# A change to a kernel

A Trainium2 kernel in Tile for eight cores. Each change is traced through the code before it is run; then its result is given, and at the end why.

## The inputs

From the reference program:

~~~python
D_MODEL = 1024
BATCH = 1
SEQ = 128
DEPTH = 1
DEC_BATCH = 1
DEC_SEQ = 512
PAST_LEN = 256
GRID_W = 64
CONV_WIDTH = 512
CONV_K = 3
NA_HEADS = 8
NA_HEAD_DIM = 64
NA_WIDTH = NA_HEADS * NA_HEAD_DIM
WIN_H = 8
WIN_W = 16
COL_BLOCK = 16
COL_BAND = 32
PEER_HEADS = 8
PEER_KEY_DIM = 256
N_KEYS = 128
N_EXPERTS = N_KEYS * N_KEYS
PEER_TOPK = 16
PEER_BLOCK = 128
LN_EPS = 1e-5
NEG_INF = -1e30
ALPHA = (2 * DEPTH) ** 0.25
BETA = (8 * DEPTH) ** -0.25
IN_COLS = 3 * CONV_WIDTH + 3 * NA_WIDTH + 2 * D_MODEL
IN_SPLITS = (CONV_WIDTH, 2 * CONV_WIDTH, 3 * CONV_WIDTH,
             3 * CONV_WIDTH + NA_WIDTH, 3 * CONV_WIDTH + 2 * NA_WIDTH,
             3 * CONV_WIDTH + 3 * NA_WIDTH, 3 * CONV_WIDTH + 3 * NA_WIDTH + D_MODEL)
kernel_name = "hybrid_flow_shortconv_natten_peer_step"
_drawn_inputs = setup_float32
def setup_float32(seed: int = 0) -> dict:
    key = jax.random.key(0)
    ks = jax.random.split(key, 24)
    def nrm(k, shape, s):
        return jax.random.normal(k, shape, jnp.float32) * s
    cache_shape = (DEC_BATCH, DEPTH, PAST_LEN, NA_HEADS, NA_HEAD_DIM)
    return {
        'x_prompt': nrm(ks[0], (BATCH, SEQ, D_MODEL), 1.0),
        'x_sample': nrm(ks[1], (DEC_BATCH, DEC_SEQ, D_MODEL), 1.0),
        'cache_k': nrm(ks[2], cache_shape, 1.0),
        'cache_v': nrm(ks[3], cache_shape, 1.0),
        'c': nrm(ks[4], (DEC_BATCH, D_MODEL), 1.0),
        'c_ctx': nrm(ks[5], (D_MODEL,), 1.0),
        'w_ada': nrm(ks[6], (DEPTH, D_MODEL, 6 * D_MODEL), 0.5 * D_MODEL ** -0.5),
        'b_ada': nrm(ks[7], (DEPTH, 6 * D_MODEL), 0.02),
        'w_in': nrm(ks[8], (DEPTH, D_MODEL, IN_COLS), D_MODEL ** -0.5),
        'conv_w': nrm(ks[9], (DEPTH, CONV_K, CONV_WIDTH), CONV_K ** -0.5),
        'w_conv_out': nrm(ks[10], (DEPTH, CONV_WIDTH, D_MODEL), CONV_WIDTH ** -0.5),
        'w_na_out': nrm(ks[11], (DEPTH, NA_WIDTH, D_MODEL), NA_WIDTH ** -0.5),
        'rpb': nrm(ks[12], (DEPTH, NA_HEADS, 2 * WIN_H - 1, 2 * WIN_W - 1), 0.1),
        'w_o': nrm(ks[13], (DEPTH, D_MODEL, D_MODEL), BETA * D_MODEL ** -0.5),
        'ln1_g': 1.0 + nrm(ks[14], (DEPTH, D_MODEL), 0.02),
        'ln1_b': nrm(ks[15], (DEPTH, D_MODEL), 0.02),
        'w_query': nrm(ks[16], (DEPTH, D_MODEL, PEER_HEADS * PEER_KEY_DIM), D_MODEL ** -0.5),
        'sub_keys': nrm(ks[17], (DEPTH, PEER_HEADS, 2, N_KEYS, PEER_KEY_DIM // 2), (PEER_KEY_DIM // 2) ** -0.5),
        'expert_u': nrm(ks[18], (DEPTH, N_EXPERTS, D_MODEL), D_MODEL ** -0.5),
        'expert_v': nrm(ks[19], (DEPTH, N_EXPERTS, D_MODEL), BETA),
        'ln2_g': 1.0 + nrm(ks[20], (DEPTH, D_MODEL), 0.02),
        'ln2_b': nrm(ks[21], (DEPTH, D_MODEL), 0.02),
    }
def setup_float32(seed=0):
    import zlib
    import numpy as np
    out = dict(_drawn_inputs(seed))
    spreads = {}
    factors = {'cache_k': 7.762, 'cache_v': 6.773, 'rpb': 64.0, 'ln2_g': 8.702, 'ln2_b': 8.108}
    for name, (base, spread) in spreads.items():
        noise = np.random.default_rng([zlib.crc32(name.encode()), seed]).standard_normal(out[name].shape)
        drawn = base * np.exp(spread * noise) if base else spread * noise
        out[name] = __import__('jax').numpy.asarray(drawn.astype(out[name].dtype))
    for name, factor in factors.items():
        out[name] = (out[name] * factor).astype(out[name].dtype)
    return out
def setup_inputs():
    return {k: jnp.asarray(v).astype(jnp.bfloat16) for k, v in setup_float32(0).items()}
~~~

## The kernel

This version passes the check below. Parts that the changes do not touch are left out, as marked.

~~~python
import numpy as np
import ml_dtypes
import concourse.bass as bass
import concourse.tile as tile
from concourse import mybir
BF = mybir.dt.bfloat16
F32 = mybir.dt.float32
U32 = mybir.dt.uint32
OP = mybir.AluOpType
AF = mybir.ActivationFunctionType
AX = mybir.AxisListType
GROUPS = [list(range(8))]
TG = [(0, 32), (32, 80)]
ALPHA = 2.0 ** 0.25
EPS = 1e-5
NEG = -1e30
def input_shard_spec():
    c8 = ("core_a", "core_b", "hbm")
    return {
        "w_ada": (None, None, c8),
        "b_ada": (None, c8),
        "conv_w": (None, None, c8),
# ... lines 23 to 32 left out
def _window_mask():
    qc = np.arange(64)[:, None]
    kc = np.arange(64)[None, :]
    cs = np.clip(qc - 8, 0, 48)
    inw = (kc >= cs) & (kc < cs + 16)
    m = np.where(inw, 0.0, NEG)
    m = m[::-1]
    return np.concatenate([m, m], 0).astype(ml_dtypes.bfloat16)
def kernel(tc, ins, outs):
    nc = tc.nc
    V, S, G, PE, SY = nc.vector, nc.scalar, nc.gpsimd, nc.tensor, nc.sync
# ... lines 44 to 47 left out
    sel_d = nc.inline_tensor(np.tile(np.eye(16), (8, 1)).astype(ml_dtypes.bfloat16))
    rpb_d = nc.dram_tensor("rpb_scratch", (15, 128), BF)
    x_p, x_s = ins["x_prompt"][0], ins["x_sample"][0]
    def exchange(out, src, pattern, kind):
        with tc.collective(replica_groups=GROUPS, shared_outs=[out], sems=1) as cc:
            (recv,) = cc.sems
            inc = cc.remote_dma_broadcast_einops(out, src, remote_sem=recv, **{kind: pattern})
            cc.wait_inc(recv, inc, acquire=[out])
    from contextlib import ExitStack
    with ExitStack() as ctx:
        ctx.enter_context(nc.allow_low_precision(reason="bf16 operands"))
        W = ctx.enter_context(tc.sbuf_pool(name="W", bufs=1))
        psA = ctx.enter_context(tc.psum_pool(name="psA", bufs=2))
        psT = ctx.enter_context(tc.psum_pool(name="psT", bufs=2))
        psG = ctx.enter_context(tc.psum_pool(name="psG", bufs=1))
        def pa():
            return psA.tile([128, 2, 512], F32, tag="A", name="pa")
        def pt(shape, dt=F32):
            return psT.tile(shape, dt, tag="t", name="pt")
        UN = ctx.enter_context(tc.sbuf_pool(name="UN", bufs=6))
        T1 = ctx.enter_context(tc.sbuf_pool(name="T1", bufs=1))
        T2 = ctx.enter_context(tc.sbuf_pool(name="T2", bufs=2))
        ph1 = ExitStack()
        E1 = ph1.enter_context(tc.sbuf_pool(name="E1", bufs=1))
        def after(inst, prev):
            tc.add_manual_dep(inst.ins, prev.ins.name, mybir.DependencyInfo(mybir.DependencyClass.Sync, mybir.DependencyReason.DATA), reason="order loads")
        def order(inst, prev):
            tc.add_manual_dep(inst.ins, prev.ins.name, mybir.DependencyInfo(mybir.DependencyClass.NoSync, mybir.DependencyReason.DATA), reason="issue order")
        gated = []
        tail = {}
        def on(key, inst):
            if key in tail:
                order(inst, tail[key])
            tail[key] = inst
            return inst
        def run(insts):
            on("pe", insts[0])
            tail["pe"] = insts[-1]
        def dv(inst):
            return on("dve", inst)
        def ac(inst):
            return on("act", inst)
        warm = W.tile([128, 1], F32, name="warm")
        V.memset(warm[:], 0.0)
        S.activation(warm[:], warm[:], AF.Tanh)
        cin = E1.tile([128, 2, 8], BF, name="cin")
        SY.dma_start(out=cin[:, 0, :], in_=ins["c_ctx"][:].rearrange("(p k) -> p k", k=8))
        S.dma_start(out=cin[:, 1, :], in_=ins["c"][0].rearrange("(p k) -> p k", k=8))
        wada = E1.tile([128, 8, 768], BF, tag="big16", name="wada")
# ... lines 97 to 100 left out
        rp = E1.tile([15, 128], BF, name="rp")
        V.memset(rp[:], 0.0)
        S.dma_start(out=rp[:, 48:79], in_=ins["rpb"][0, 0])
        bada = E1.tile([1, 768], BF, name="bada")
        SY.dma_start(out=bada[:], in_=ins["b_ada"][:, :])
        S.dma_start(out=rpb_d[:, :], in_=rp[:])
        ident = W.tile([128, 128], BF, name="ident")
        SY.dma_start(out=ident[:], in_=ident_d[:, :])
        xn_ = E1.tile([128, 5, 1024], BF, tag="big10", name="xnat")
        SY.dma_start(out=xn_[:, 0, :], in_=x_p[:, :])
# ... lines 111 to 113 left out
        bias = E1.tile([128, 16, 64], BF, name="bias")
        V.memset(bias[:], 0.0)
        flip = E1.tile([128, 128], BF, name="flip")
        skew = bass.AP(rpb_d, 0, [[1, 64], [128, 15], [1, 64]])
        mask = E1.tile([128, 64], BF, name="mask")
        prm = E1.tile([32, 128], BF, name="prm")
        prc = E1.tile([3, 128], BF, name="prc")
        V.memset(prc[:], 0.0)
        kc_n = E1.tile([128, 2, 64], BF, name="kcn")
        vc_n = E1.tile([128, 2, 64], BF, name="vcn")
        win = E1.tile([128, 8, 5, 128], BF, name="win")
# ... lines 125 to 134 left out
        gated.append(SY.dma_start(out=kc_n[:], in_=ins["cache_k"][0, 0, :, 0, :].rearrange("(c p) d -> p c d", p=128)))
        gated.append(SY.dma_start(out=vc_n[:], in_=ins["cache_v"][0, 0, :, 0, :].rearrange("(c p) d -> p c d", p=128)))
        gated.append(SY.dma_start(out=prc[:, 64:128], in_=ins["conv_w"][0]))
        for n, nm in enumerate(["ln1_g", "ln1_b", "ln2_g", "ln2_b"]):
            gated.append(SY.dma_start(out=prm[8 * n:8 * n + 8, :], in_=ins[nm][0].rearrange("(n p) -> n p", p=128)))
        gated.append(SY.dma_start(out=win[:, :, 3, :], in_=wv[:, :, bass.ds(pid * 128 + 3072, 128)]))
        gated.append(SY.dma_start(out=win[:, :, 4, :], in_=wv[:, :, bass.ds(pid * 128 + 4096, 128)]))
        wcn = E1.tile([128, 8, 128], BF, name="wcn")
        gated.append(SY.dma_start(out=wcn[0:64], in_=ins["w_na_out"][0].rearrange("(r p) c -> p r c", p=64)))
        gated.append(SY.dma_start(out=wcn[64:128], in_=ins["w_conv_out"][0].rearrange("(r p) c -> p r c", p=64)))
        wo = E1.tile([128, 8, 1024], BF, tag="big16", name="wo")
        wo_v = ins["w_o"][0].rearrange("(k p) c -> p k c", p=128)
        woloads = [SY.dma_start(out=wo[:, q, :], in_=wo_v[:, q, :]) for q in range(4)]
        xo = E1.tile([80, 1024], BF, name="xo")
        gated.append(SY.dma_start(out=xo[0:16, :], in_=x_p[bass.ds(pid * 16, 16), :]))
# ... lines 150 to 152 left out
        sk = E1.tile([128, 2, 128], BF, name="sk")
        wq = E1.tile([128, 8, 256], BF, name="wq")
        skload = SY.dma_start(out=sk[:], in_=ins["sub_keys"][0, 0].rearrange("h k d -> k h d"))
        SY.dma_start(out=wq[:], in_=ins["w_query"][0].rearrange("(k p) c -> p k c", p=128))
        sel = W.tile([128, 16], BF, name="sel")
        SY.dma_start(out=sel[:], in_=sel_d[:, :])
        UT = W.tile([128, 8, 2048], BF, name="UT")
        uloads = []
        un_tiles = []
        for q in range(16):
            un = UN.tile([128, 1024], BF, tag="un", name="un")
# ... lines 164 to 167 left out
        ones2 = W.tile([1, 2], BF, name="ones2")
        V.memset(ones2[:], 1.0)
        onesb = W.tile([128, 128], BF, name="onesb")
        V.memset(onesb[:], 1.0 / 1024)
        epst = W.tile([128, 1], F32, name="epst")
        V.memset(epst[:], EPS)
        iot = W.tile([128, 128, 16], BF, name="iot")
        io_a = G.iota(iot[:], pattern=[[1, 128], [0, 16]], base=0, channel_multiplier=0, allow_small_or_imprecise_dtypes=True)
        io16 = W.tile([128, 16, 16], BF, name="io16")
        io_b = G.iota(io16[:], pattern=[[1, 16], [0, 16]], base=0, channel_multiplier=0, allow_small_or_imprecise_dtypes=True)
        cth = E1.tile([128, 2, 8], F32, name="cth")
        S.activation(cth[:], cin[:], AF.Tanh, scale=0.5)
        csl = E1.tile([128, 2, 8], F32, name="csl")
        V.tensor_scalar(csl[:], cth[:], 0.5, 0.5, op0=OP.mult, op1=OP.add)
        csb = E1.tile([128, 2, 8], BF, name="csb")
# ... lines 183 to 189 left out
        mown = E1.tile([128, 12], F32, name="mown")
# ... lines 191 to 193 left out
        mods = W.tile([128, 8, 12], F32, name="mods")
        exchange(mods[:], mown[:], "R p f -> S p R f", "repeat")
        md = mods[:].rearrange("p r (m c) -> p (r m) c", c=2)
        xT = W.tile([128, 8, 640], BF, tag="A0", name="xT")
# ... lines 198 to 205 left out
        pf_ = psG.tile([128, 512], F32, tag="h", name="pfill")
        for i in range(8):
            PE.matmul(pf_[:], ident[:], xn_[:, 4, 0:512], start=True, stop=True)
        sc1p = E1.tile([128, 8, 2], F32, name="sc1p")
        got_mods = V.tensor_scalar_add(sc1p[:], md[:, 8:16, :], 1.0)
        uT = W.tile([128, 8, 768], BF, tag="A1", name="uT")
# ... lines 212 to 220 left out
        SEG = [(1, 0, 0, 128), (0, 0, 128, 512)]
        SEGR = [SEG[1], SEG[0]]
        pj = {}
        def proj(ch, part, ks=range(8)):
            if ch not in pj:
                pj[ch] = pa()
            o, n = [(128, 512), (0, 128)][part]
            run([PE.matmul(pj[ch][:, part, 0:n], win[:, k, ch, :], uT[:, k, o:o + n], start=(k == 0), stop=(k == 7)) for k in ks])
            return pj[ch]
        qx = E1.tile([128, 640], BF, name="qx")
        kb = E1.tile([128, 640], BF, name="kb")
        vc = E1.tile([128, 640], BF, name="vc")
        qT, kT, vT = qx[0:64], kb[0:64], vc[0:64]
        hS = E1.tile([128, 640 + 4], BF, name="hS")
        V.memset(hS[:], 0.0)
        vn = E1.tile([128, 5, 64], BF, name="vn")
        HO = {0: 1, 128: 131, 256: 259}
# ... lines 238 to 244 left out
        cwT = E1.tile([128, 3], F32, name="cwT")
# ... lines 246 to 248 left out
        kcT = E1.tile([64, 256], BF, name="kcT")
# ... lines 250 to 254 left out
        AT = ph1.enter_context(tc.sbuf_pool(name="AT", bufs=2))
        yT = E1.tile([128, 640], BF, name="yT")
        ybig = E1.tile([128, 5120], BF, tag="big10", name="yall")
        yall = [ybig[:, 0:2048].rearrange("p (r n) -> p r n", r=8), ybig[:, 2048:5120].rearrange("p (r n) -> p r n", r=8)]
        CG = [(0, 256), (256, 640)]
        gth = [E1.tile([128, 2, b - a], F32, name=f"gth{g}") for g, (a, b) in enumerate(CG)]
        st = {}
# ... lines 262 to 277 left out
        def a_max(m):
            ap, nk, q0 = st[m]
            mx = AT.tile([128, 1], F32, tag="mx", name="mx")
            dv(V.tensor_reduce(mx[:], ap, axis=AX.XY if nk == 768 else AX.X, op=OP.max, negate=True))
            st[m] = (ap, nk, q0, mx)
        def a_exp(m):
            ap, nk, q0, mx = st[m]
            pr = AT.tile([128, nk], BF, tag=f"pr{nk}", name="pr")
            sm = AT.tile([128, 1], F32, tag="sm", name="sm")
            dst = pr[:].rearrange("p (a b) -> p a b", a=2) if nk == 768 else pr[:]
            ac(S.activation(dst, ap, AF.Exp, bias=mx[:], scale=1.0, accum_out=sm[:]))
            st[m] = (pr, nk // 128, q0, sm)
        def a_turn(m):
            pr, nch, q0, sm = st[m]
            rs = AT.tile([128, 1], F32, tag="rs", name="rs")
            dv(V.reciprocal(rs[:], sm[:]))
            ptr = psG.tile([128, nch, 128], BF, tag="g", name="ptr")
            run([PE.transpose(ptr[:, c, :], pr[:, c * 128:(c + 1) * 128], ident[:]) for c in range(nch)])
            prT = AT.tile([128, nch, 128], BF, tag=f"prT{nch}", name="prT")
            dv(V.tensor_copy(prT[:], ptr[:]))
            st[m] = (prT, nch, q0, rs)
        def a_values(m):
            prT, nch, q0, rs = st[m]
            po = pt([128, 64])
            run([PE.matmul(po[:], prT[:, c, :], vn[:, 0, :] if m < 0 else vn[:, c + 1, :] if c < 4 else vc_n[:, c - 4, :],
                           start=(c == 0), stop=(c == nch - 1)) for c in range(nch)])
            yn = AT.tile([128, 64], BF, tag="yn", name="yn")
            ac(S.mul(yn[:], po[:], rs[:]))
            st[m] = (yn, q0)
        def a_out(m):
            yn, q0 = st[m]
            py = pt([64, 128], BF)
            run([PE.transpose(py[:], yn[:], ident[:])])
            ac(S.copy(yT[0:64, q0:q0 + 128], py[:]))
        def gate_mm(g, i, ks=range(8)):
            a, b = CG[g]
            if g == 0:
                if i == 0 and 0 in ks:
                    st["g"] = psG.tile([128, 2, 256], F32, tag="h", name="pgate")
                p = st["g"][:, i]
            else:
                pg = psG.tile([128, 384], F32, tag="h", name="pgate")
                p = pg[:]
            run([PE.matmul(p, win[:, k, 3 + i, :], uT[:, k, a:b], start=(k == 0), stop=(k == 7)) for k in ks])
            st["g", g, i] = p
        def gate_act(g, i):
            if g == 0:
                ac(S.activation(gth[g][:], st["g"][:], AF.Tanh, scale=0.5))
            else:
                ac(S.activation(gth[g][:, i], st["g", g, i], AF.Tanh, scale=0.5))
        def conv(g):
            if g == 0:
                pcw = pt([128, 2, 128])
                run([PE.matmul(pcw[:, c], dg[64:128, i, :], hS[64:128, HO[128 * c] - 1 + i:HO[128 * c] - 1 + i + 128], start=(i == 0), stop=(i == 2))
                     for c in range(2) for i in range(3)])
            else:
                pcw = psG.tile([128, 384], F32, tag="h", name="pcw")
                run([PE.matmul(pcw[:], dg[64:128, i, :], hS[64:128, HO[256] - 1 + i:HO[256] - 1 + i + 384], start=(i == 0), stop=(i == 2)) for i in range(3)])
            a, b = CG[g]
            src = pcw[64:128].rearrange("p c n -> p (c n)") if g == 0 else pcw[64:128]
            dv(V.tensor_tensor(yT[64:128, a:b], src, kb[64:128, a:b], op=OP.mult))
        dg = E1.tile([128, 3, 128], BF, name="dg")
        proj(2, 0, range(4))
# ... lines 341 to 344 left out
        for i in range(3):
            dv(V.tensor_scalar(dg[64:128, i, :], ident[64:128, :], cwT[64:128, i:i + 1], None, op0=OP.mult))
        a_max(-1)
        a_max(0)
# ... lines 349 to 379 left out
        prmT = W.tile([128, 32], F32, name="prmT")
        def cmap(name, base):
            t = (W if name == "ga2m" else E1).tile([128, 8, 80], BF, name=name)
            for c, (a, b) in enumerate([(0, 16), (16, 80)]):
                on("pool", G.tensor_copy(t[:, :, a:b], base(c).unsqueeze(2).to_broadcast([128, 8, b - a])))
            return t
        ga1h = W.tile([128, 8, 2], F32, name="ga1h")
        V.tensor_scalar(ga1h[:], md[:, 16:24, :], 0.5, None, op0=OP.mult)
        a2 = W.tile([128, 8, 2], F32, name="a2")
        b2 = W.tile([128, 8, 2], F32, name="b2")
        V.tensor_scalar_add(a2[:], md[:, 32:40, :], 1.0)
        lg = prmT[:, 0:8].unsqueeze(2).to_broadcast([128, 8, 2])
        lb = prmT[:, 8:16].unsqueeze(2).to_broadcast([128, 8, 2])
        ga1m = cmap("ga1m", lambda c: ga1h[:, :, c])
        ga2m = cmap("ga2m", lambda c: md[:, 40:48, c])
        gate_mm(0, 1, range(3, 8))
        gate_act(0, 0)
        a_max(2)
        a_turn(1)
        a_exp(2)
        gate_mm(1, 0)
        dv(V.tensor_copy(prmT[:], pp[:]))
        dv(V.tensor_tensor(b2[:], a2[:], lb, op=OP.mult))
        dv(V.tensor_tensor(b2[:], b2[:], md[:, 24:32, :], op=OP.add))
        dv(V.tensor_tensor(a2[:], a2[:], lg, op=OP.mult))
        a_scores(3)
        a_values(1)
# ... lines 407 to 409 left out
        a_exp(3)
        gate_act(1, 0)
        un_n = [0]
        def utrans():
            i = un_n[0]
            un_n[0] += 1
            p = psG.tile([128, 8, 128], BF, tag="gh"[i % 2], name="pu")
            run([PE.transpose(p[:, k, :], un_tiles[i][:, k * 128:(k + 1) * 128], ident[:]) for k in range(8)])
            ac(S.copy(UT[:, :, i * 128:(i + 1) * 128], p[:]))
        mr = []
        def merge(g):
            a, b = CG[g]
            n = b - a
            p = pa()
            mm = []
            for r in range(8):
                mm.append(PE.matmul(p[:, 1, 0:n], wcn[0:64, r, :], yall[g][0:64, r, :], start=(r == 0), stop=(r == 7)))
                mm.append(PE.matmul(p[:, 0, 0:n], wcn[64:128, r, :], yall[g][64:128, r, :], start=(r == 0), stop=(r == 7)))
            run(mm)
            mm_ = E1.tile([128, 2, 384], F32, tag="f1", name="mm_")
            for i in range(2):
                dv(V.scalar_tensor_tensor(mm_[:, i, 0:n], gth[g][:, i], 1.0, p[:, i, 0:n], op0=OP.add, op1=OP.mult))
            mt = E1.tile([128, 8, n // 8], BF, name=f"mt{g}")
            dv(V.tensor_tensor(mt[:].rearrange("p r (t s) -> p t r s", s=16), mm_[:, 0, 0:n].rearrange("p (t r s) -> p t r s", r=8, s=16),
                               mm_[:, 1, 0:n].rearrange("p (t r s) -> p t r s", r=8, s=16), op=OP.add))
            mr.append(E1.tile([128, 8, n // 8], BF, name=f"mr{g}"))
            exchange(mr[g][:], mt[:], "R p S f -> S p R f", "rearrange")
        def ones_sum(xin, ncol):
            ps = pt([128, ncol])
            run([PE.matmul(ps[:], onesb[:], xin[:, n, :], start=(n == 0), stop=(n == 7)) for n in range(8)])
            return ps
        def ln_centre(pool, xin, pmn, ncol, tag):
            xc = pool.tile([128, 8, ncol], BF, tag=tag + "xc", name="lnxc")
            dv(V.tensor_tensor(xc[:], xin, pmn[:].unsqueeze(1).to_broadcast([128, 8, ncol]), op=OP.subtract))
            sq = (D2 if pool is not W else E1).tile([128, 8, ncol], BF, tag=tag + "sq", name="lnsq")
            dv(V.tensor_tensor(sq[:], xc[:], xc[:], op=OP.mult))
            return xc, sq
        def ln_rstd(pool, pvr, ncol, tag):
            sd = pool.tile([128, ncol], F32, tag=tag + "sd", name="lnsd")
            ac(S.activation(sd[:], pvr[:], AF.Sqrt, bias=epst[:], scale=1.0))
            dv(V.reciprocal(sd[:], sd[:]))
            return sd
        x1b = {}
        l1 = {}
        u2g = []
        def wo_mm(g):
            a, b = TG[g]
            n_ = b - a
            p = pt([128, 8, n_])
            run([PE.matmul(p[:, n, :], wo[:, r, n * 128:(n + 1) * 128], mr[g][:, r, :], start=(r == 0 and n == 0), stop=(r == 7), skip_group_check=True) for r in range(8) for n in range(8)])
            l1[g] = p
        def l_sum(g):
            a, b = TG[g]
            n_ = b - a
            x1 = E1.tile([128, 8, n_], F32, name=f"x1_{g}")
            x1b[g] = E1.tile([128, 8, n_], BF, name=f"x1b{g}")
            dv(V.tensor_tensor(x1[:], l1[g][:], ga1m[:, :, a:b], op=OP.mult))
            dv(V.scalar_tensor_tensor(x1b[g][:].rearrange("p a b -> p (a b)"), xoT[g][:].rearrange("p a b -> p (a b)"), ALPHA,
                                      x1[:].rearrange("p a b -> p (a b)"), op0=OP.mult, op1=OP.add))
        def l_mean(g):
            a, b = TG[g]
            l1[g] = ones_sum(x1b[g], b - a)
        def l_centre(g):
            a, b = TG[g]
            xc, sq = ln_centre(W, x1b[g][:], l1[g], b - a, f"l1{g}")
            t1 = E1.tile([128, 8, b - a], BF, name=f"t1_{g}")
            l1[g] = (xc, t1, sq)
        def l_var(g):
            a, b = TG[g]
            xc, t1, sq = l1[g]
            dv(V.tensor_tensor(t1[:], xc[:], a2m[:, :, a:b], op=OP.mult))
            l1[g] = (xc, t1, ones_sum(sq, b - a))
        def l_root(g):
            a, b = TG[g]
            xc, t1, pvr = l1[g]
            sd = W.tile([128, b - a], F32, name=f"sd{g}")
            ac(S.activation(sd[:], pvr[:], AF.Sqrt, bias=epst[:], scale=1.0))
            l1[g] = (xc, sd, t1)
        def l_fin(g):
            a, b = TG[g]
            xc, sd, t1 = l1[g]
            dv(V.reciprocal(sd[:], sd[:]))
            uf = E1.tile([128, 8, b - a], BF, name=f"uf_{g}")
            dv(V.tensor_tensor(uf[:], t1[:], sd[:].unsqueeze(1).to_broadcast([128, 8, b - a]), op=OP.mult))
            uo = E1.tile([128, 8, b - a], BF, name=f"u2o_{g}")
            dv(V.tensor_tensor(uo[:], uf[:], b2m[:, :, a:b], op=OP.add))
            ug = W.tile([128, 8, 8, b - a], BF, tag=f"u2T{g}", name=f"u2T_{g}")
            exchange(ug[:].rearrange("p r k s -> p r (k s)"), uo[:].rearrange("p k s -> p (k s)"), "R p f -> S p R f", "repeat")
            u2g.append(ug)
        merge(0)
        for q in range(4):
            after(uloads[q], tail["dve"])
        a2m = cmap("a2m", lambda c: a2[:, :, c])
        b2m = cmap("b2m", lambda c: b2[:, :, c])
# ... lines 504 to 507 left out
        xoT = [E1.tile([128, 8, b - a], BF, name=f"xoT{g}") for g, (a, b) in enumerate(TG)]
        px = pt([128, 8, 80], BF)
        run([PE.transpose(px[:, k, :], xo[:, k * 128:(k + 1) * 128], ident[0:80, 0:80]) for k in range(8)])
        for g, (a, b) in enumerate(TG):
            dv(V.tensor_copy(xoT[g][:], px[:, :, a:b]))
        a_values(3)
        a_out(3)
        exchange(yall[1], yT[:, 256:640], "R p f -> S p R f", "repeat")
        ac(S.activation(warm[:], yT[:, 512:513], AF.Sqrt, bias=epst[:], scale=0.0))
        skT = E1.tile([128, 2, 128], BF, name="skT")
        ps = pt([128, 2, 128], BF)
        run([PE.transpose(ps[:, h, :], sk[:, h, :], ident[:]) for h in range(2)])
        ac(S.copy(skT[:], ps[:]))
        wqT = E1.tile([128, 2, 8, 128], BF, name="wqT")
        for h in range(2):
            p = psG.tile([128, 8, 128], BF, tag="gh"[h], name="pw")
            run([PE.transpose(p[:, k, :], wq[:, k, h * 128:(h + 1) * 128], ident[:]) for k in range(8)])
            ac(S.copy(wqT[:, h], p[:]))
        wqk = W.tile([128, 8, 256], BF, name="wqk")
        def fuse_query(k2):
            p = psG.tile([128, 2, 256], F32, tag="gh"[k2 % 2], name="pf")
            run([PE.matmul(p[:, kk, h * 128:(h + 1) * 128], wqT[:, h, 2 * k2 + kk, :], skT[:, h, :], start=True, stop=True)
                 for kk in range(2) for h in range(2)])
            ac(S.copy(wqk[:, 2 * k2:2 * k2 + 2, :], p[:]))
        wo_mm(0)
        l_sum(0)
        l_mean(0)
        l_centre(0)
        fuse_query(0)
        l_var(0)
        l_root(0)
        l_fin(0)
        for q in (4, 5):
            after(uloads[q], tail["dve"])
        fuse_query(1)
        ac(S.activation(warm[:], l1[0][1][:, 0:1], AF.Gelu))
        fuse_query(2)
        fuse_query(3)
        utrans()
        utrans()
        gate_mm(1, 1)
        gate_act(1, 1)
        utrans()
        tk = {}
        def scores(t):
            us = T1.tile([128, 8, 8, 16], BF, tag="us", name="us")
            gi = 0 if t < 2 else 1
            o = 16 * t - TG[gi][0]
            src = u2g[gi][:, :, :, o:o + 16].rearrange("p r k s -> p k r s")
            if t < 2:
                dv(V.tensor_copy(us[:], src))
            else:
                ac(S.copy(us[:], src))
            p = pt([128, 256])
            run([PE.matmul(p[:], us[:, k].rearrange("p r s -> p (r s)"), wqk[:, k, :], start=(k == 0), stop=(k == 7)) for k in range(8)])
            sc = T2.tile([128, 256], F32, tag="sc", name="sc")
            ac(S.copy(sc[:], p[:]))
            tk[t] = sc
        tks = {}
        def topk_a(t):
            sc = tk[t]
            vv = T2.tile([128, 2, 16], F32, tag="vv", name="vv")
            ix = T2.tile([128, 2, 16], U32, tag="ix", name="ix")
            s2 = T1.tile([128, 256], F32, tag="s2", name="s2")
            for h in range(2):
                sp, sq = sc[:, h * 128:(h + 1) * 128], s2[:, h * 128:(h + 1) * 128]
                dv(V.max(vv[:, h, 0:8], sp))
                dv(V.max_index(ix[:, h, 0:8], vv[:, h, 0:8], sp))
                dv(V.match_replace(sq, vv[:, h, 0:8], sp, -3e38))
                dv(V.max(vv[:, h, 8:16], sq))
                dv(V.max_index(ix[:, h, 8:16], vv[:, h, 8:16], sq))
            ixf = T2.tile([128, 2, 16], BF, tag="ixf", name="ixf")
            cd = T1.tile([128, 16, 16], F32, tag="cd", name="cd")
            dv(V.tensor_tensor(cd[:], vv[:, 0, :].unsqueeze(2).to_broadcast([128, 16, 16]),
                               vv[:, 1, :].unsqueeze(1).to_broadcast([128, 16, 16]), op=OP.add))
            dv(V.tensor_copy(ixf[:], ix[:]))
            tks[t] = (cd, ixf)
        def topk_b(t):
            cd, ixf = tks[t]
            cdf = cd[:].rearrange("p a b -> p (a b)")
            tv = T2.tile([128, 16], F32, tag="tv", name="tv")
            px_ = T2.tile([128, 16], U32, tag="px", name="px_")
            c2 = T1.tile([128, 256], F32, tag="s2", name="c2")
            dv(V.max(tv[:, 0:8], cdf))
            dv(V.max_index(px_[:, 0:8], tv[:, 0:8], cdf))
            dv(V.match_replace(c2[:], tv[:, 0:8], cdf, -3e38))
            dv(V.max(tv[:, 8:16], c2[:]))
            zz = T2.tile([128, 16], F32, tag="zz", name="zz")
            dv(V.tensor_scalar(zz[:], tv[:], tv[:, 0:1], None, op0=OP.subtract))
            dv(V.max_index(px_[:, 8:16], tv[:, 8:16], c2[:]))
            ac(S.activation(zz[:], zz[:], AF.Tanh, scale=0.5))
            tks[t] = (px_, ixf, zz)
        def topk_c(t):
            px_, ixf, zz = tks[t]
            ab = T2.tile([128, 2, 16], U32, tag="ab", name="ab")
            dv(V.tensor_single_scalar(ab[:, 0, :], px_[:], 4, op=OP.logical_shift_right))
            dv(V.tensor_single_scalar(ab[:, 1, :], px_[:], 15, op=OP.bitwise_and))
            abf = T2.tile([128, 2, 16], BF, tag="abf", name="abf")
            dv(V.tensor_copy(abf[:], ab[:]))
            ijg = T2.tile([128, 3, 16], BF, tag="ijg", name="ijg")
            eq = T1.tile([128, 2, 16, 16], BF, tag="eq", name="eq")
            for h in range(2):
                dv(V.tensor_tensor(eq[:, h], io16[:], abf[:, h, :].unsqueeze(1).to_broadcast([128, 16, 16]), op=OP.is_equal))
            dv(V.tensor_tensor(eq[:], eq[:], ixf[:].unsqueeze(3).to_broadcast([128, 2, 16, 16]), op=OP.mult))
            dv(V.tensor_reduce(ijg[:, 0:2, :], eq[:].rearrange("p h a k -> p h k a"), axis=AX.X, op=OP.add))
            dn = T2.tile([128, 16], F32, tag="dn", name="dn")
            dv(V.tensor_scalar(dn[:], zz[:], -1.0, 1.0, op0=OP.mult, op1=OP.add))
            dv(V.reciprocal(dn[:], dn[:]))
            sm = T2.tile([128, 1], F32, tag="gsm", name="gsm")
            dv(V.scalar_tensor_tensor(dn[:], zz[:], 1.0, dn[:], op0=OP.add, op1=OP.mult, accum_out=sm[:]))
            dv(V.reciprocal(sm[:], sm[:]))
            dv(V.tensor_scalar(ijg[:, 2, :], dn[:], sm[:], None, op0=OP.mult))
            tk[t] = ijg
        A = [W.tile([128, 16, 8, b - a], BF, tag=f"A{g}", name=f"A{g}") for g, (a, b) in enumerate(TG)]
        def dense(gi, i2, vgate=()):
            a, b = TG[gi]
            n = 8 * (b - a)
            p = pa()
            mm = []
            for j in range(2):
                i = 2 * i2 + j
                for k in range(8):
                    mm.append(PE.matmul(p[:, j, 0:n], UT[:, k, i * 128:(i + 1) * 128], u2g[gi][:, :, k, :], start=(k == 0), stop=(k == 7)))
            run(mm)
            for q in vgate:
                after(q[0], mm[q[1]])
            ac(S.activation(A[gi][:, 2 * i2:2 * i2 + 2], p[:, :, 0:n].rearrange("p i (r s) -> p i r s", r=8), AF.Gelu))
        kvo = W.tile([128, 2, 64], BF, name="kvo")
        pk2 = pt([128, 64], BF)
        run([PE.transpose(pk2[:], kT[:, 0:128], ident[0:64, 0:64])])
        dv(V.tensor_copy(kvo[:, 0, :], pk2[:]))
        dv(V.tensor_copy(kvo[:, 1, :], vn[:, 0, :]))
        rc = {}
        ob = {}
        gts = {}
        def send(t):
            ijg = tk[t]
            pj = pt([16, 3, 128], BF)
            run([PE.transpose(pj[:, c, :], ijg[:, c, :], ident[:]) for c in range(3)])
            snd = T2.tile([16, 3, 128], BF, tag="snd", name="snd")
            ac(S.copy(snd[:], pj[:]))
            rc[t] = T1.tile([128, 3, 16], BF, name=f"rcv{t}")
            exchange(rc[t][:], snd[:], "R l c (S s) -> S (R l) c s", "rearrange")
        scores(0)
        scores(1)
        topk_a(0)
        dense(0, 0)
        merge(1)
        topk_b(0)
        utrans()
        utrans()
        dense(0, 1)
        topk_c(0)
        wo_mm(1)
        l_sum(1)
        utrans()
        utrans()
        l_mean(1)
        topk_a(1)
        send(0)
        dense(0, 2)
        l_centre(1)
        utrans()
        utrans()
        topk_b(1)
        l_var(1)
        l_root(1)
        dense(0, 3)
        l_fin(1)
        ph1.close()
        E2 = ctx.enter_context(tc.sbuf_pool(name="E2", bufs=1, reuse_waits="tile"))
        D2 = ctx.enter_context(tc.sbuf_pool(name="D2", bufs=2, reuse_waits="tile"))
        GT = ctx.enter_context(tc.sbuf_pool(name="GT", bufs=4, reuse_waits="tile"))
        VV = E2.tile([128, 16, 1024], BF, name="VV")
        vloads = [SY.dma_start(out=VV[:, q, :], in_=ins["expert_v"][0, q * 128:(q + 1) * 128, :]) for q in range(16)]
        def vg(n):
            return [(vloads[2 * n], 0), (vloads[2 * n + 1], 8)]
        def onehot(t):
            rcv = rc[t]
            oj = D2.tile([128, 128, 16], BF, tag="oj", name="oj")
            dv(V.tensor_tensor(oj[:], iot[:], rcv[:, 1, :].unsqueeze(1).to_broadcast([128, 128, 16]), op=OP.is_equal))
            oi = D2.tile([128, 128, 16], BF, tag="oi", name="oi")
            dv(V.tensor_tensor(oi[:], iot[:], rcv[:, 0, :].unsqueeze(1).to_broadcast([128, 128, 16]), op=OP.is_equal))
            dv(V.tensor_tensor(oi[:], oi[:], rcv[:, 2, :].unsqueeze(1).to_broadcast([128, 128, 16]), op=OP.mult))
            ob[t] = (oj, oi)
        gsb = {}
        def gates(t, half):
            oj, oi = ob[t]
            if half == 0:
                gsb[t] = D2.tile([128, 8, 16, 16], BF, tag="gs", name="gs")
            gs = gsb[t]
            for q in (2 * half, 2 * half + 1):
                p = psG.tile([128, 4, 128], F32, tag="gh"[q % 2], name="pg")
                mm = []
                for s4 in range(4):
                    s = q * 4 + s4
                    mm.append(PE.matmul(p[:, s4, :], oj[:, :, s], oi[:, :, s], start=True, stop=True))
                run(mm)
                ac(S.copy(gs[:, :, :, 4 * q:4 * q + 4].rearrange("p r i s -> p s (r i)"), p[:]))
            if half:
                gts[t] = GT.tile([128, 8, 16, 16], BF, tag="gt", name=f"gt{t}")
                exchange(gts[t][:].rearrange("p r i s -> p r (i s)"), gs[:].rearrange("p r i s -> p r (i s)"), "R p S f -> S p R f", "rearrange")
        def weight(t):
            gi = 0 if t < 2 else 1
            o = 16 * t - TG[gi][0]
            pm_ = D2.tile([128, 16, 8, 16], BF, tag="P", name="P")
            dv(V.tensor_tensor(pm_[:], A[gi][:, :, :, o:o + 16], gts[t][:].rearrange("p r i s -> p i r s"), op=OP.mult))
            tk[t] = pm_
        yrs = {}
        def combine(t, hooks):
            pm_ = tk[t]
            py = pa()
            n = 0
            mm = []
            for hf in range(2):
                for i in range(16):
                    if n in hooks:
                        if mm:
                            run(mm)
                            mm = []
                        hooks[n]()
                    mm.append(PE.matmul(py[:, hf, :], pm_[:, i].rearrange("p r s -> p (r s)"), VV[:, i, hf * 512:(hf + 1) * 512], start=(i == 0), stop=(i == 15)))
                    n += 1
            run(mm)
            ys = D2.tile([128, 1024], BF, tag="ys", name="ys")
            ac(S.copy(ys[:, 0:512], py[:, 0, :]))
            if t == 4:
                dv(V.tensor_copy(ys[:, 512:1024], py[:, 1, :]))
            else:
                ac(S.copy(ys[:, 512:1024], py[:, 1, :]))
            yr = D2.tile([128, 1024], BF, tag="yr", name="yr")
            exchange(yr[:], ys[:], "R (S s) d -> S (R s) d", "rearrange")
            yrs[t] = yr
        fin = {}
        osA = E2.tile([16, 3, 1024], BF, name="osA")
        osB = E2.tile([16, 2, 1024], BF, name="osB")
        def f_sum(t):
            pyt = pt([128, 8, 16])
            run([PE.matmul(pyt[:, n, :], yrs[t][:, n * 128:(n + 1) * 128], sel[:], start=True, stop=True) for n in range(8)])
            z = D2.tile([128, 8, 16], F32, tag="z", name="z")
            ts_ = slice(16 * t, 16 * t + 16)
            dv(V.tensor_tensor(z[:], pyt[:], ga2m[:, :, ts_], op=OP.mult))
            zb = D2.tile([128, 8, 16], BF, tag="zb", name="zb")
            dv(V.tensor_tensor(zb[:], z[:], rb[:, :, ts_], op=OP.add))
            fin[t] = zb
        def f_mean(t):
            fin[t] = ln_centre(D2, fin[t][:], ones_sum(fin[t], 16), 16, "l2")
        def f_var(t):
            xc, sq = fin[t]
            pvr = ones_sum(sq, 16)
            xo2 = D2.tile([128, 8, 16], F32, tag="xo2", name="xo2")
            dv(V.tensor_tensor(xo2[:], xc[:], prmT[:, 16:24].unsqueeze(2).to_broadcast([128, 8, 16]), op=OP.mult))
            sd = ln_rstd(D2, pvr, 16, "l2")
            dv(V.tensor_tensor(xo2[:], xo2[:], sd[:].unsqueeze(1).to_broadcast([128, 8, 16]), op=OP.mult))
            o = D2.tile([128, 8, 16], BF, tag="ob", name="ob")
            dv(V.tensor_tensor(o[:], xo2[:], prmT[:, 24:32].unsqueeze(2).to_broadcast([128, 8, 16]), op=OP.add))
            fin[t] = o
        def f_rows(t):
            os_, slot = (osA, t) if t < 3 else (osB, t - 3)
            pob = pt([16, 8, 128], BF)
            run([PE.transpose(pob[:, n, :], fin[t][:, n, :], ident[:]) for n in range(8)])
            ac(S.copy(os_[:, slot, 0:512], pob[:, 0:4, :].rearrange("p a b -> p (a b)")))
            dv(V.tensor_copy(os_[:, slot, 512:1024], pob[:, 4:8, :].rearrange("p a b -> p (a b)")))
        def deliver(oa, os_, ts):
            exchange(oa, os_, "R s d -> S (R s) d", "repeat")
            for n, t in enumerate(ts):
                if t == 0:
                    dst = outs[0][0]
                else:
                    dst = outs[1][0].rearrange("(t p) d -> t p d", t=4)[t - 1]
                SY.dma_start(out=dst, in_=oa[:, n * 1024:(n + 1) * 1024])
        utrans()
        topk_c(1)
        utrans()
        dense(0, 4)
        utrans()
        send(1)
        utrans()
        onehot(0)
        dense(0, 5, vg(0))
        utrans()
        utrans()
        scores(2)
        topk_a(2)
        dense(0, 6, vg(1))
        gates(0, 0)
        gates(0, 1)
        utrans()
        dense(0, 7, vg(2))
        topk_b(2)
        scores(3)
        topk_c(2)
        dense(1, 0, vg(3))
        send(2)
        onehot(1)
        topk_a(3)
        dense(1, 1, vg(4))
        gates(1, 0)
        gates(1, 1)
        topk_b(3)
        dense(1, 2, vg(5))
        topk_c(3)
        weight(0)
        scores(4)
        onehot(2)
        dense(1, 3, vg(6))
        send(3)
        topk_a(4)
        dense(1, 4, vg(7))
        gates(2, 0)
        gates(2, 1)
        topk_b(4)
        dense(1, 5)
        topk_c(4)
        weight(1)
        kva = W.tile([128, 8, 128], BF, name="kva")
        exchange(kva[:], kvo[:].rearrange("p a d -> p (a d)"), "R p f -> S p R f", "repeat")
        SY.dma_start(out=outs[2][0, 0], in_=kva[:, :, 0:64])
        SY.dma_start(out=outs[3][0, 0], in_=kva[:, :, 64:128])
        dense(1, 6)
        send(4)
        onehot(3)
        rb = W.tile([128, 8, 80], F32, name="rb")
        la = W.tile([128, 16], F32, name="la")
        dv(V.tensor_scalar(la[:], prmT[:, 0:16], ALPHA, None, op0=OP.mult))
        for gi, (a, b) in enumerate(TG):
            xc, sd = l1[gi][:2]
            r_ = G.tensor_tensor(rb[:, :, a:b], xc[:], sd[:].unsqueeze(1).to_broadcast([128, 8, b - a]), op=OP.mult)
            after(r_, tail["pe"])
        G.tensor_tensor(rb[:], rb[:], la[:, 0:8].unsqueeze(2).to_broadcast([128, 8, 80]), op=OP.mult)
        G.tensor_tensor(rb[:], rb[:], la[:, 8:16].unsqueeze(2).to_broadcast([128, 8, 80]), op=OP.add)
        dense(1, 7)
        gates(3, 0)
        gates(3, 1)
        onehot(4)
        ac(S.activation(warm[:], A[1][:, 15, 0, 47:48], AF.Sqrt, bias=epst[:], scale=0.0))
        combine(0, {16: lambda: gates(4, 0), 24: lambda: gates(4, 1)})
        oaB = W.tile([128, 2, 1024], BF, tag="u2T0", name="oaB")
        for t in range(1, 5):
            weight(t + 1) if t < 4 else None
            combine(t, {16: lambda: f_sum(t - 1), 20: lambda: f_mean(t - 1), 24: lambda: f_var(t - 1), 31: lambda: f_rows(t - 1)})
            if t == 3:
                oaA = W.tile([128, 3, 1024], BF, tag="u2T1", name="oaA")
# ... lines 851 to 858 left out
~~~

## The check

Each version is built for the chip and then run in the instruction-level simulator with its race detector on. The run must end, and the outputs must be finite and agree with the reference within bounds. A version can fail by a data race, a semaphore race, a deadlock, NaN or inf, wrong values, a read of memory that it has not written, or a refusal by the build. The simulator fills memory that was never written with NaN and refuses most reads of bytes that still belong to an earlier tile. Tile gives a tile its slot at its first write; tiles of one tag take their slots in the order in which the code first writes them, while other ready work may be reordered; a deadlock over slots is found when the kernel is built.

## Change 1, to the kernel above

~~~diff
--- before.py
+++ after.py
@@ -316,8 +316,10 @@
                     st["g"] = psG.tile([128, 2, 256], F32, tag="h", name="pgate")
                 p = st["g"][:, i]
             else:
-                pg = psG.tile([128, 384], F32, tag="h", name="pgate")
-                p = pg[:]
+                if 0 in ks:
+                    pg = psG.tile([128, 384], F32, tag="h", name="pgate")
+                    st["g", g, i] = pg[:]
+                p = st["g", g, i]
             run([PE.matmul(p, win[:, k, 3 + i, :], uT[:, k, a:b], start=(k == 0), stop=(k == 7)) for k in ks])
             st["g", g, i] = p
         def gate_act(g, i):
@@ -410,14 +412,18 @@
         a_exp(3)
         gate_act(1, 0)
         un_n = [0]
-        def utrans():
+        def utrans(dve=False):
             i = un_n[0]
             un_n[0] += 1
-            p = psG.tile([128, 8, 128], BF, tag="gh"[i % 2], name="pu")
+            p = psG.tile([128, 8, 128], BF, tag="hg"[i % 2], name="pu")
             run([PE.transpose(p[:, k, :], un_tiles[i][:, k * 128:(k + 1) * 128], ident[:]) for k in range(8)])
-            ac(S.copy(UT[:, :, i * 128:(i + 1) * 128], p[:]))
+            if dve:
+                dv(V.tensor_copy(UT[:, :, i * 128:(i + 1) * 128], p[:]))
+            else:
+                ac(S.copy(UT[:, :, i * 128:(i + 1) * 128], p[:]))
         mr = []
-        def merge(g):
+        pmg = {}
+        def merge_mm(g):
             a, b = CG[g]
             n = b - a
             p = pa()
@@ -426,6 +432,11 @@
                 mm.append(PE.matmul(p[:, 1, 0:n], wcn[0:64, r, :], yall[g][0:64, r, :], start=(r == 0), stop=(r == 7)))
                 mm.append(PE.matmul(p[:, 0, 0:n], wcn[64:128, r, :], yall[g][64:128, r, :], start=(r == 0), stop=(r == 7)))
             run(mm)
+            pmg[g] = p
+        def merge(g):
+            a, b = CG[g]
+            n = b - a
+            p = pmg[g]
             mm_ = E1.tile([128, 2, 384], F32, tag="f1", name="mm_")
             for i in range(2):
                 dv(V.scalar_tensor_tensor(mm_[:, i, 0:n], gth[g][:, i], 1.0, p[:, i, 0:n], op0=OP.add, op1=OP.mult))
@@ -496,8 +507,9 @@
             ug = W.tile([128, 8, 8, b - a], BF, tag=f"u2T{g}", name=f"u2T_{g}")
             exchange(ug[:].rearrange("p r k s -> p r (k s)"), uo[:].rearrange("p k s -> p (k s)"), "R p f -> S p R f", "repeat")
             u2g.append(ug)
+        merge_mm(0)
         merge(0)
-        for q in range(4):
+        for q in range(6):
             after(uloads[q], tail["dve"])
         a2m = cmap("a2m", lambda c: a2[:, :, c])
         b2m = cmap("b2m", lambda c: b2[:, :, c])
@@ -511,53 +523,61 @@
         for g, (a, b) in enumerate(TG):
             dv(V.tensor_copy(xoT[g][:], px[:, :, a:b]))
         a_values(3)
+        gate_mm(1, 1, range(0, 2))
         a_out(3)
         exchange(yall[1], yT[:, 256:640], "R p f -> S p R f", "repeat")
-        ac(S.activation(warm[:], yT[:, 512:513], AF.Sqrt, bias=epst[:], scale=0.0))
         skT = E1.tile([128, 2, 128], BF, name="skT")
         ps = pt([128, 2, 128], BF)
         run([PE.transpose(ps[:, h, :], sk[:, h, :], ident[:]) for h in range(2)])
         ac(S.copy(skT[:], ps[:]))
         wqT = E1.tile([128, 2, 8, 128], BF, name="wqT")
-        for h in range(2):
-            p = psG.tile([128, 8, 128], BF, tag="gh"[h], name="pw")
+        def turn_query(h):
+            p = psG.tile([128, 8, 128], BF, tag="g", name="pw")
             run([PE.transpose(p[:, k, :], wq[:, k, h * 128:(h + 1) * 128], ident[:]) for k in range(8)])
             ac(S.copy(wqT[:, h], p[:]))
         wqk = W.tile([128, 8, 256], BF, name="wqk")
         def fuse_query(k2):
-            p = psG.tile([128, 2, 256], F32, tag="gh"[k2 % 2], name="pf")
+            p = psG.tile([128, 2, 256], F32, tag="g", name="pf")
             run([PE.matmul(p[:, kk, h * 128:(h + 1) * 128], wqT[:, h, 2 * k2 + kk, :], skT[:, h, :], start=True, stop=True)
                  for kk in range(2) for h in range(2)])
             ac(S.copy(wqk[:, 2 * k2:2 * k2 + 2, :], p[:]))
+        turn_query(0)
         wo_mm(0)
+        turn_query(1)
+        ac(S.activation(warm[:], yT[:, 512:513], AF.Sqrt, bias=epst[:], scale=0.0))
+        gate_mm(1, 1, range(2, 4))
         l_sum(0)
         l_mean(0)
+        gate_mm(1, 1, range(4, 7))
         l_centre(0)
-        fuse_query(0)
         l_var(0)
         l_root(0)
         l_fin(0)
-        for q in (4, 5):
-            after(uloads[q], tail["dve"])
+        ac(S.activation(warm[:], l1[0][1][:, 0:1], AF.Gelu))
+        gate_mm(1, 1, range(7, 8))
+        gate_act(1, 1)
+        fuse_query(0)
         fuse_query(1)
-        ac(S.activation(warm[:], l1[0][1][:, 0:1], AF.Gelu))
+        utrans(True)
         fuse_query(2)
         fuse_query(3)
-        utrans()
-        utrans()
-        gate_mm(1, 1)
-        gate_act(1, 1)
-        utrans()
+        merge_mm(1)
+        utrans(True)
+        utrans(True)
         tk = {}
-        def scores(t):
-            us = T1.tile([128, 8, 8, 16], BF, tag="us", name="us")
+        uss = {}
+        def pick(t, dve):
+            us = T2.tile([128, 8, 8, 16], BF, tag="us", name="us")
             gi = 0 if t < 2 else 1
             o = 16 * t - TG[gi][0]
             src = u2g[gi][:, :, :, o:o + 16].rearrange("p r k s -> p k r s")
-            if t < 2:
+            if dve:
                 dv(V.tensor_copy(us[:], src))
             else:
                 ac(S.copy(us[:], src))
+            uss[t] = us
+        def scores(t):
+            us = uss[t]
             p = pt([128, 256])
             run([PE.matmul(p[:], us[:, k].rearrange("p r s -> p (r s)"), wqk[:, k, :], start=(k == 0), stop=(k == 7)) for k in range(8)])
             sc = T2.tile([128, 256], F32, tag="sc", name="sc")
@@ -595,10 +615,10 @@
             zz = T2.tile([128, 16], F32, tag="zz", name="zz")
             dv(V.tensor_scalar(zz[:], tv[:], tv[:, 0:1], None, op0=OP.subtract))
             dv(V.max_index(px_[:, 8:16], tv[:, 8:16], c2[:]))
-            ac(S.activation(zz[:], zz[:], AF.Tanh, scale=0.5))
             tks[t] = (px_, ixf, zz)
         def topk_c(t):
             px_, ixf, zz = tks[t]
+            ac(S.activation(zz[:], zz[:], AF.Tanh, scale=0.5))
             ab = T2.tile([128, 2, 16], U32, tag="ab", name="ab")
             dv(V.tensor_single_scalar(ab[:, 0, :], px_[:], 4, op=OP.logical_shift_right))
             dv(V.tensor_single_scalar(ab[:, 1, :], px_[:], 15, op=OP.bitwise_and))
@@ -632,11 +652,6 @@
             for q in vgate:
                 after(q[0], mm[q[1]])
             ac(S.activation(A[gi][:, 2 * i2:2 * i2 + 2], p[:, :, 0:n].rearrange("p i (r s) -> p i r s", r=8), AF.Gelu))
-        kvo = W.tile([128, 2, 64], BF, name="kvo")
-        pk2 = pt([128, 64], BF)
-        run([PE.transpose(pk2[:], kT[:, 0:128], ident[0:64, 0:64])])
-        dv(V.tensor_copy(kvo[:, 0, :], pk2[:]))
-        dv(V.tensor_copy(kvo[:, 1, :], vn[:, 0, :]))
         rc = {}
         ob = {}
         gts = {}
@@ -648,31 +663,33 @@
             ac(S.copy(snd[:], pj[:]))
             rc[t] = T1.tile([128, 3, 16], BF, name=f"rcv{t}")
             exchange(rc[t][:], snd[:], "R l c (S s) -> S (R l) c s", "rearrange")
+        pick(0, True)
+        pick(1, True)
         scores(0)
+        merge(1)
+        dense(0, 0)
         scores(1)
         topk_a(0)
-        dense(0, 0)
-        merge(1)
-        topk_b(0)
-        utrans()
         utrans()
         dense(0, 1)
-        topk_c(0)
         wo_mm(1)
         l_sum(1)
         utrans()
         utrans()
+        topk_b(0)
+        dense(0, 2)
         l_mean(1)
-        topk_a(1)
-        send(0)
-        dense(0, 2)
+        topk_c(0)
         l_centre(1)
         utrans()
         utrans()
-        topk_b(1)
+        dense(0, 3)
         l_var(1)
         l_root(1)
-        dense(0, 3)
+        send(0)
+        utrans()
+        utrans()
+        topk_a(1)
         l_fin(1)
         ph1.close()
         E2 = ctx.enter_context(tc.sbuf_pool(name="E2", bufs=1, reuse_waits="tile"))
@@ -776,72 +793,78 @@
                 else:
                     dst = outs[1][0].rearrange("(t p) d -> t p d", t=4)[t - 1]
                 SY.dma_start(out=dst, in_=oa[:, n * 1024:(n + 1) * 1024])
+        dense(0, 4)
+        topk_b(1)
+        utrans()
         utrans()
         topk_c(1)
-        utrans()
-        dense(0, 4)
-        utrans()
+        dense(0, 5, vg(0))
+        onehot(0)
         send(1)
-        utrans()
-        onehot(0)
-        dense(0, 5, vg(0))
-        utrans()
-        utrans()
+        pick(2, False)
+        utrans()
+        utrans()
+        dense(0, 6, vg(1))
         scores(2)
+        utrans()
         topk_a(2)
-        dense(0, 6, vg(1))
         gates(0, 0)
+        dense(0, 7, vg(2))
         gates(0, 1)
-        utrans()
-        dense(0, 7, vg(2))
         topk_b(2)
+        pick(3, False)
+        dense(1, 0, vg(3))
         scores(3)
         topk_c(2)
-        dense(1, 0, vg(3))
-        send(2)
         onehot(1)
         topk_a(3)
         dense(1, 1, vg(4))
+        send(2)
         gates(1, 0)
-        gates(1, 1)
         topk_b(3)
         dense(1, 2, vg(5))
+        gates(1, 1)
         topk_c(3)
         weight(0)
+        pick(4, False)
+        dense(1, 3, vg(6))
         scores(4)
+        send(3)
         onehot(2)
-        dense(1, 3, vg(6))
-        send(3)
         topk_a(4)
         dense(1, 4, vg(7))
         gates(2, 0)
-        gates(2, 1)
         topk_b(4)
         dense(1, 5)
+        gates(2, 1)
         topk_c(4)
         weight(1)
-        kva = W.tile([128, 8, 128], BF, name="kva")
-        exchange(kva[:], kvo[:].rearrange("p a d -> p (a d)"), "R p f -> S p R f", "repeat")
-        SY.dma_start(out=outs[2][0, 0], in_=kva[:, :, 0:64])
-        SY.dma_start(out=outs[3][0, 0], in_=kva[:, :, 64:128])
+        onehot(3)
         dense(1, 6)
         send(4)
-        onehot(3)
+        gates(3, 0)
+        dense(1, 7)
+        gates(3, 1)
+        ac(S.activation(warm[:], A[1][:, 15, 0, 47:48], AF.Sqrt, bias=epst[:], scale=0.0))
+        onehot(4)
+        kvo = W.tile([128, 2, 64], BF, name="kvo")
+        pk2 = pt([128, 64], BF)
+        run([PE.transpose(pk2[:], kT[:, 0:128], ident[0:64, 0:64])])
+        dv(V.tensor_copy(kvo[:, 0, :], pk2[:]))
+        dv(V.tensor_copy(kvo[:, 1, :], vn[:, 0, :]))
+        kva = W.tile([128, 8, 128], BF, name="kva")
         rb = W.tile([128, 8, 80], F32, name="rb")
         la = W.tile([128, 16], F32, name="la")
         dv(V.tensor_scalar(la[:], prmT[:, 0:16], ALPHA, None, op0=OP.mult))
         for gi, (a, b) in enumerate(TG):
             xc, sd = l1[gi][:2]
-            r_ = G.tensor_tensor(rb[:, :, a:b], xc[:], sd[:].unsqueeze(1).to_broadcast([128, 8, b - a]), op=OP.mult)
-            after(r_, tail["pe"])
-        G.tensor_tensor(rb[:], rb[:], la[:, 0:8].unsqueeze(2).to_broadcast([128, 8, 80]), op=OP.mult)
-        G.tensor_tensor(rb[:], rb[:], la[:, 8:16].unsqueeze(2).to_broadcast([128, 8, 80]), op=OP.add)
-        dense(1, 7)
-        gates(3, 0)
-        gates(3, 1)
-        onehot(4)
-        ac(S.activation(warm[:], A[1][:, 15, 0, 47:48], AF.Sqrt, bias=epst[:], scale=0.0))
+            dv(V.tensor_tensor(rb[:, :, a:b], xc[:], sd[:].unsqueeze(1).to_broadcast([128, 8, b - a]), op=OP.mult))
+        dv(V.tensor_tensor(rb[:], rb[:], la[:, 0:8].unsqueeze(2).to_broadcast([128, 8, 80]), op=OP.mult))
+        dv(V.tensor_tensor(rb[:], rb[:], la[:, 8:16].unsqueeze(2).to_broadcast([128, 8, 80]), op=OP.add))
         combine(0, {16: lambda: gates(4, 0), 24: lambda: gates(4, 1)})
+        exchange(kva[:], kvo[:].rearrange("p a d -> p (a d)"), "R p f -> S p R f", "repeat")
+        SY.dma_start(out=outs[2][0, 0], in_=kva[:, :, 0:64])
+        SY.dma_start(out=outs[3][0, 0], in_=kva[:, :, 64:128])
         oaB = W.tile([128, 2, 1024], BF, tag="u2T0", name="oaB")
         for t in range(1, 5):
             weight(t + 1) if t < 4 else None
~~~

### Trace

1. The diff, hunk by hunk.
 - `gate_mm`: the g=1 tile (psG tag "h") is allocated only when `0 in ks`, and kept in `st["g", 1, i]`.
 - `utrans`: gains `dve`; the tag order becomes "hg".
 - `merge`: split into `merge_mm` (psA slot kept in `pmg`) and `merge`.
 - uloads: six are gated after `merge(0)` instead of four.
 - The middle block: `gate_mm(1, 1)` runs in slices, `pw` and `pf` use only tag "g", and the warm activations, `utrans` calls and `merge_mm(1)` move.
 - `scores`: split, with `pick` writing `us` in T2.
 - `topk`: the Tanh moves to `topk_c`.
 - `kvo`: moves far down.
 - The schedules before and after `ph1.close()` are rewritten; `rb` moves from `G` to `V`.

2. Split gate. The calls are `range(0,2)`, `(2,4)`, `(4,7)` and `(7,8)`. The first contains 0, so it allocates `pg` and stores it under `("g",1,1)`; the others read it back. k=0 carries start and k=7 carries stop, each once. `pg` is 384 fp32 = 1536 bytes, one bank. Does another "h" tile come in between? `turn_query` and `fuse_query` now use "g", and the first `utrans` (i=0, tag "h") follows `gate_act(1, 1)`. Matmuls of `wo_mm(0)`, `l_mean` and `l_var` fall between, but in psT tiles, so in other banks. The Trainium skill's PSUM page says that a start clears bits only in its own bank and quadrants, so the partial sum survives. `gate_mm(1, 0)` also starts at k=0. Closed.

3. `merge_mm`. `pmg[0]` is set directly before `merge(0)`. `merge_mm(1)` takes a psA slot and `merge(1)` reads it before `dense(0, 0)`; only `scores(0)`, in psT, uses PE meanwhile. With bufs=2 there is no slot cycle. The read of `yall[1]` follows the earlier `exchange`. No fault here.

4. `pick`. `us` in T2 has two slots. pick(0) and pick(1) come first, then scores(0) and scores(1); pick(2) takes slot 0 again after scores(0). Each `uss[t]` is written before its `scores(t)`. `u2g[1]` is appended by `l_fin(1)`, before pick(2). One `us` is 8·8·16·2 = 2 KiB, so net growth is 2 KiB, and the total cannot be formed. V and S both accept these SBUF operands.

5. Tanh in `topk_c`: `zz` is written in `topk_b` and carried in `tks[t]`, then read there. The T2 slots alternate by t, and topk_c(t) precedes topk_b(t+1) for every t: topk_c(0) comes before topk_b(1), and so on through 4. Closed.

6. `utrans` copying on V reads bf16 PSUM and writes SBUF, which the PSUM page permits. Its tile is 8·128·2 = 2048 bytes, one bank. `un_tiles[i]` follows a counter, so the question is how many calls remain. The old text had 3 before `tk`, then 2+2+2 before `ph1.close()`, then 4+2+1 after it: 16 in all, matching the 16 blocks of UT's 2048 columns.

7. The new count, call by call.
 - Before `tk = {}`: `utrans(True)` three times, blocks 0–2.
 - After `topk_a(0)`: one, since the hunk deletes one of the two there; block 3.
 - After `l_sum(1)`: two, blocks 4–5.
 - After `l_centre(1)`: two, blocks 6–7.
 - After `send(0)`: two, blocks 8–9.
 - After `topk_b(1)`: two, blocks 10–11.
 - After `pick(2, False)`: two, blocks 12–13.
 - After `scores(2)`: one, block 14.
 - After `gates(0, 1)`, the old call is deleted.
 The total is 15. Block 15, `UT[:, :, 1920:2048]`, gets no write from any printed line.

8. Reads against writes. `dense` uses `UT[:, k, i * 128:(i + 1) * 128]` with i = 2·i2 + j.
 - `dense(0, 0)` needs blocks 0 and 1; three are done.
 - `dense(0, 3)` needs 6 and 7; eight are done.
 - `dense(0, 4)` needs 8 and 9; ten are done.
 - `dense(0, 5)` needs 10 and 11; twelve are done.
 - `dense(0, 6)` needs 12 and 13; fourteen are done.
 - `dense(0, 7)` needs 14 and 15; block 15 is missing.
 Could another line fill it? `utrans` is the only printed writer, and its counter never reaches 15. UT sits in W with bufs=1 and shares no tag, and no memset of UT is printed. `PE.matmul(... UT[:, k, 1920:2048] ...)` therefore loads bytes never written. The simulator has NaN there. `dense(1, 7)` repeats the read. This holds on every schedule.

9. `kvo` after `ph1.close()`. `PE.transpose(pk2[:], kT[:, 0:128], ...)` reads `kb`, and `V.tensor_copy(kvo[:, 1, :], vn[:, 0, :])` reads `vn`; both belong to E1, closed before E2, D2 and GT open. E2 takes 32768 + 6144 + 4096 = 43008 bytes, and D2 follows with oj and oi at 8192 bytes each over two slots. The printed E1 tiles ahead of `kb` total roughly 51 KiB, so `kb` may well lie under oi, if the new pools start where E1 did. Then `onehot(0)` would write there long before the transpose, and the read would find another tile's data. Alternatively, if oi waits on `kb`'s release, and that release counts the late transpose, there is a cycle: the transpose is ordered on "pe" behind `gates(0, 0)`, which needs oi. Exact addresses and the release rule are not settled by printed lines. Either way the read outlives its pool.

10. `rb` on V: `xc` and `sd` come from W through `l1[gi][:2]`, which `l_fin` leaves holding (xc, sd, t1). t1 is in E1 but not read here. `rb` is written before `f_sum` reads it in `combine(1)`. `la` precedes on V. `kva` has its exchange after combine(0). No new fault.

11. uloads. Six loads wait on the DVE tail after `merge(0)`, and UN has six slots; load 6 needs `utrans` 0 to finish. Nothing in `merge(0)` waits for an expert load. Load 15 needs block 9's slot, freed by the tenth call. The loads complete; the last un tile is merely never transposed.

12. Weighing. The missing sixteenth `utrans` is certain: `dense(0, 7)` reads UT columns 1920–2047, which were never written. The late `kT`/`vn` reads are a second fault; they could surface as a stale read or, at the build, as a cycle or refusal, depending on placement. The unwritten read is certain and both faults point to the same class, so the forecast is a read of memory not holding its data.

Verdict before the run: it reads memory that it has not written, or goes out of bounds (chance of passing: 2 in 100).

### Result

The version was refused by the build.

~~~text
ValueError: Not enough space for pool "GT" with 16 kb per partition, max_allocated=0 in MemoryType.SB. There was 15.5625 kb per partition left
Pool allocated at kernel.py:795
~~~

## Trying a fix

The message's 16 kb is GT: four slots of 8·16·16·2 = 4096 bytes. Only 15.5625 kb were left, so 448 bytes are missing. Change 1 moved `us`, 2048 bytes, from one T1 slot to two T2 slots, adding 2 kb; without that, 17.5625 kb would remain. The repair must return at least 448 bytes. `kva` is also 8·128·2 = 2048 bytes and is first written after `scores(4)`, the last reader of `us`, so it can take a "us" slot and W loses 2 kb, while `pick` keeps both slots. Two faults of steps 7 and 9 are mended too: the sixteenth `utrans` returns before `dense(0, 7)`, and `kvo` is filled from `kT` and `vn` before `ph1.close()`.

~~~diff
--- before.py
+++ after.py
@@ -692,4 +692,9 @@
         topk_a(1)
         l_fin(1)
+        kvo = W.tile([128, 2, 64], BF, name="kvo")
+        pk2 = pt([128, 64], BF)
+        run([PE.transpose(pk2[:], kT[:, 0:128], ident[0:64, 0:64])])
+        dv(V.tensor_copy(kvo[:, 0, :], pk2[:]))
+        dv(V.tensor_copy(kvo[:, 1, :], vn[:, 0, :]))
         ph1.close()
         E2 = ctx.enter_context(tc.sbuf_pool(name="E2", bufs=1, reuse_waits="tile"))
@@ -808,4 +813,5 @@
         scores(2)
         utrans()
+        utrans()
         topk_a(2)
         gates(0, 0)
@@ -848,10 +854,5 @@
         ac(S.activation(warm[:], A[1][:, 15, 0, 47:48], AF.Sqrt, bias=epst[:], scale=0.0))
         onehot(4)
-        kvo = W.tile([128, 2, 64], BF, name="kvo")
-        pk2 = pt([128, 64], BF)
-        run([PE.transpose(pk2[:], kT[:, 0:128], ident[0:64, 0:64])])
-        dv(V.tensor_copy(kvo[:, 0, :], pk2[:]))
-        dv(V.tensor_copy(kvo[:, 1, :], vn[:, 0, :]))
-        kva = W.tile([128, 8, 128], BF, name="kva")
+        kva = T2.tile([128, 8, 128], BF, tag="us", name="kva")
         rb = W.tile([128, 8, 80], F32, name="rb")
         la = W.tile([128, 16], F32, name="la")
~~~

With 2 kb returned, 17.5625 kb remain for GT's 16, leaving 1.5625 kb. `utrans` now runs 16 times, with blocks 14 and 15 ready before `dense(0, 7)`. `pk2` takes a psT slot whose earlier user is drained by `l_root(1)`, so no cycle is seen. New risks are the exchange into a reused T2 slot, which `yr` and `oaB` already do in their pools, and a scheduling fault in the rewritten order that the space refusal hid. Passing is more likely than not. Chance of passing: 73 in 100.

The patched version passed the check.

The run confirms that the pools fit and that the three edits together pass; it was not run on a chip. The patch cures the space fault for the check and keeps both `us` slots. It gives up the late place of the `kvo` lines. No run tested the added `utrans` or the moved `kvo` lines alone. By the printed code the missing call leaves `dense(0, 7)` reading UT columns that nothing writes; how the late `kvo` reads would have shown is open.

## Why change 1 failed

Tiles of one tag share slots sized to the largest, and a pool takes that size once per buffer. All pools still open when another opens must fit beside it; the build's message shows this rule applied. Before the change a single `us` slot in T1 kept the sum inside the limit, with 1.5625 KiB to spare. The change puts two `us` slots in T2 instead, 2 KiB more, so GT, the last pool to open, lacks 448 bytes. E1 was already closed by `ph1.close()` and counts for nothing there.

On a chip. The build refuses this version, so no program exists and nothing reaches a chip.

The trace in hindsight. Step 4 went wrong. It found the right number, "net growth is 2 KiB", then dropped it with "the total cannot be formed". The printed tiles allow the sum. With 32-byte padding, W comes to 83,392 bytes, UN 12,288, T1 3,552, T2 9,472, E2 43,008, D2 45,184 and GT 16,384, together 213,280. The Trainium skill's SBUF page gives about 208 KiB usable, about 212,800 bytes, so the printed tiles alone overshoot by about 480. The message's shortfall is 448.

Step 3 is false in one clause: between `merge_mm(1)` and `merge(1)` not only `scores(0)` uses PE, since two `utrans(True)` calls stand there as well. Their tiles are in psG, so its finding on the psA slots is not changed. Step 12 then ranked a runtime read first, although a build refusal precedes any read.

Step 7's count of 15 `utrans` calls is right, and the patched version adds the sixteenth. Step 9's late `kT` and `vn` reads are absent from the patched version, where they stand before `ph1.close()`. How either would have failed was not run.

To carry over. When a change makes a pool larger, by more buffers, a new tag or a larger tile, add up in bytes the pools open together wherever that pool is open, leaving out closed ones, before dismissing the growth.
